# A change to a kernel

A Trainium2 kernel in raw Bass. Each change is traced through the code before it is run; then its result is given, and at the end why.

## The inputs

From the reference program:

~~~python
D_MODEL = 1024
BATCH = 1
SEQ = 512
DEPTH = 1
D_MIX = D_MODEL
D_HG = D_MIX // 2
HG_HEAD_DIM = 128
HG_HEADS = D_HG // HG_HEAD_DIM
D_RG = D_MIX - D_HG
RG_BLOCKS = 8
RG_BLOCK_DIM = D_RG // RG_BLOCKS
RG_CONV_W = 4
RG_CONV_LEFT = RG_CONV_W // 2
RG_C = 8.0
D_FF = 2816
CHUNK = 64
EPS = 1e-6
N_MOD = 9
IN_COLS = 5 * D_HG + 2 * D_RG
kernel_name = "hymba_hgrn2_rglru_macaron_adaln"
~~~

The reference program's inputs, by name, type and shape:

~~~text
x: float32 [1, 512, 1024]
c: float32 [1, 1024]
w_ada: float32 [1, 1024, 9216]
b_ada: float32 [1, 9216]
ffn1_norm: float32 [1, 1024]
ffn1_w1: float32 [1, 1024, 2816]
ffn1_w3: float32 [1, 1024, 2816]
ffn1_w2: float32 [1, 2816, 1024]
mix_norm: float32 [1, 1024]
w_in: float32 [1, 1024, 3584]
hg_lb_fwd: float32 [2, 512]
hg_lb_bwd: float32 [2, 512]
hg_out_norm: float32 [1, 128]
rg_conv_w: float32 [1, 4, 512]
rg_conv_b: float32 [1, 512]
rg_wa_fwd: float32 [1, 8, 64, 64]
rg_ba_fwd: float32 [1, 512]
rg_wx_fwd: float32 [1, 8, 64, 64]
rg_bx_fwd: float32 [1, 512]
rg_lam_fwd: float32 [1, 512]
rg_wa_bwd: float32 [1, 8, 64, 64]
rg_ba_bwd: float32 [1, 512]
rg_wx_bwd: float32 [1, 8, 64, 64]
rg_bx_bwd: float32 [1, 512]
rg_lam_bwd: float32 [1, 512]
w_out: float32 [1, 1024, 1024]
ffn2_norm: float32 [1, 1024]
ffn2_w1: float32 [1, 1024, 2816]
ffn2_w3: float32 [1, 1024, 2816]
ffn2_w2: float32 [1, 2816, 1024]
final_norm: float32 [1024]
~~~

## The kernel

This version passes the check below. Parts that the changes do not touch are left out, as marked.

~~~python
from contextlib import ExitStack
from itertools import islice
import numpy as np
import concourse.bass as bass
from concourse import mybir
F32 = mybir.dt.float32
F32R = mybir.dt.float32r
U8 = mybir.dt.uint8
ALU = mybir.AluOpType
ACT = mybir.ActivationFunctionType
P = 128
HALF = P // 2
T = 512
HT = T // 2
D = 1024
FF = 2816
KD = D // P
KF = FF // P
TC = T // P
HEADS = 4
RT = 4
N_MOD = 9
EPS = 1e-6
UNIT = KD * P
# ... lines 25 to 30 left out
PLAIN = 4
U_FFN1 = 0
U_DOWN1 = U_FFN1 + 2 * PLAIN
U_MIX = U_DOWN1 + KF
N_Z = 28
U_OUT = U_MIX + N_Z
# ... lines 37 to 40 left out
PAIRS = (KF - PLAIN) // 2
# ... lines 42 to 57 left out
DOWN_ROWS, MIX_ROWS = 40, 8
# ... lines 59 to 67 left out
def build(nc, xt, wu, ws, wada, c_rows, vecs_in, bd_in, consts_in, out):
    with ExitStack() as ctx:
        place = [nc.sbuf_base + (-nc.sbuf_base) % 64]
        def at(name, shape, dt, offset):
            n = int(np.prod(shape[1:])) * (1 if dt == U8 else 4)
            return nc.alloc_sbuf_tensor_at(name, shape, dt, offset=offset), offset + (n + 63) // 64 * 64
        def sb(name, shape, dt=F32):
            t, place[0] = at(name, shape, dt, place[0])
            return t
        def on_line(offset, phase):
            return offset + (phase - offset) % LINES
        def sem(name):
            return ctx.enter_context(nc.semaphore(name))
        x = sb("x", [P, KD, T])
        h_at = place[0]
        hhi = sb("hhi", [P, KD, T], F32R)
        hlo = sb("hlo", [P, KD, T], F32R)
# ... lines 85 to 92 left out
        whi, wlo = whiw[0][:, :, 0:UNIT], wlow[0][:, :, 0:UNIT]
        hi4, lo4 = (w[0][:, :, 0:UNIT].rearrange("p u (q n) -> p u q n", q=2) for w in (hi4w, lo4w))
        vecs = sb("vecs", [P, N_VEC])
        ident = sb("ident", [P, P])
        ones = sb("ones", [P, P])
        epst = sb("epst", [P, 1])
        cs32 = sb("cs32", [P, KD, COLUMNS])
        mods = sb("mods", [P, N_MOD * KD])
        scale = sb("scale", [P, 3 * KD])
        gates = sb("gates", [P, 3 * KD])
        rms = sb("rms", [P, TC])
        rinv = sb("rinv", [P, TC])
        tmp = sb("tmp", [P, 2, T])
        small = sb("small", [P, 136])
        sp4, nsp4 = small[:, 0:8], small[:, 8:16]
        lbm, omh = small[:, 16:24], small[:, 24:32]
# ... lines 109 to 114 stand in the diff
        raw2, off = at("raw2", [P, 2, UNIT], F32, off)
        rows, _ = at("rows", [P, 2, T], F32, off)
        sq, _ = at("sq", [P, 4, T], F32, arena + 2 * KF * T * 4)
        outt, _ = at("outt", [P, KD, T], F32, h_at)
        off = arena
        ghi2, _ = at("ghi2", [P, KF, T], F32R, off)
        forms, off = at("forms", [P, 4, 2, KD // 2 * HT], F32R, off + PLAIN * T * 4)
        xs, off = at("xs", [P, 2, T], F32, off)
        sraw_a0, off = at("sraw_a0", [P, 4, T], F32, off)
# ... lines 124 to 129 stand in the diff
        lox, off = at("lox", [P, 3, T], F32R, on_line(off, PHASE + 192))
        sraw_a = (sraw_a0, raw[:].rearrange("p u (q n) -> p (u q) n", q=2))
        sraw_b = (sraw_b0, sraw_b1)
        g2_at = on_line(off, PHASE)
        g2, off = at("g2", [P, KF, T], F32, g2_at)
        glo2, _ = at("glo2", [P, KF, T], F32R, g2_at)
        h32, t_at = at("h32", [P, KD, T], F32, g2_at + PLAIN * T * 4)
# ... lines 137 to 143 left out
        p1c, off = at("p1c", [P, 2, HT], F32, c_at)
        u2, off = at("u2", [P, HT], F32, off)
        u34, off = at("u34", [P, 2, HT], F32, off)
# ... lines 147 to 152 stand in the diff
        vn, off = at("vn", [P, TC, T], F32, off)
        pt, off = at("pt", [P, TC * TC, P], F32, off)
        w3, off = at("w3", [P, 2, 3, T], F32, off)
# ... lines 156 to 161 left out
        tot, off = at("tot", [P, 2, TC], F32, off)
        etot, off = at("etot", [P, 2, 2, TC], F32, off)
        lgend, off = at("lgend", [P, TC], F32, off)
        masks, _ = at("masks", [P, 5, 32], U8, off)
        fine, _ = at("fine", [P, TC, 32], F32, off + 192)
# ... lines 167 to 182 left out
        psum = ctx.enter_context(nc.psum_tensor("psum", [P, 8, T], F32))
        bank = [psum[:, b, :] for b in range(8)]
        def modq(q):
            return bank[6][:, 4 + 4 * q:8 + 4 * q]
# ... lines 187 to 195 stand in the diff
            return sq if n == 2 else sq2
        def half_sums(n, hf):
            return bank[6 + hf][:, 0:2]
        def half_rb(n, hf):
            return bank[6 + hf][:, 0:HT]
        def half_out(n, d, hf):
# ... lines 202 to 209 stand in the diff
            return X_AT[n] + d + 1 + 2 * hf
        def scaled(n, d):
            if n == 2 and d % 3 == 2:
                return csum[:, 0:T]
# ... lines 214 to 227 left out
        hi_done, lo_done, unit_used = sem("hi_done"), sem("lo_done"), sem("unit_used")
        ones_set, cs_done, small_done = sem("ones_set"), sem("cs_done"), sem("small_done")
        ada_added, mod_ready = sem("ada_added"), sem("mod_ready")
        cols_ready = sem("cols_ready")
        c_loaded, csr_loaded, csr_done = sem("c_loaded"), sem("csr_loaded"), sem("csr_done")
        sq_done, sq_added, sq_used = sem("sq_done"), sem("sq_added"), sem("sq_used")
# ... lines 234 to 237 left out
        silu_done, gate_prod, ghi_done, glo_done = sem("silu_done"), sem("gate_prod"), sem("ghi_done"), sem("glo_done")
        half_done, x_part = sem("half_done"), sem("x_part")
# ... lines 240 to 244 left out
        g2hi_done, g2lo_done = sem("g2hi_done"), sem("g2lo_done")
        h32_done, t32_done, fhi_done, flo_done = sem("h32_done"), sem("t32_done"), sem("fhi_done"), sem("flo_done")
        x_ready, out_ready, stored = sem("x_ready"), sem("out_ready"), sem("stored")
# ... lines 248 to 253 stand in the diff
        rg_step, rg_scanned = sem("rg_step"), sem("rg_scanned")
        clamped, k_done, ln_done = sem("clamped"), sem("k_done"), sem("ln_done")
        cum_step, cum_ready, tot_ready, etot_done = sem("cum_step"), sem("cum_ready"), sem("tot_ready"), sem("etot_done")
# ... lines 257 to 265 left out
        def mod(name, i=0, n=1):
            m = MODS.index(name) * KD + i
            return mods[:, m:m + n]
        SHIFT = ("sh1", "sh2", "sh3")
        STEPS = 4 + len(LEVELS)
        COARSE = (3, 4)
        W = 32
# ... lines 273 to 321 left out
        def _(sp_):
# ... lines 323 to 339 left out
            def unit_pair(j):
                for s in range(2):
                    sp_.wait_ge(lo_done, 2 * j + (s - 1))
# ... lines 343 to 352 left out
            for n in range(2):
# ... lines 354 to 356 left out
                if n == 0:
                    sp_.wait_ge(lo_done, 5)
# ... lines 359 to 361 left out
                sp_.wait_ge(lo_done, u_down)
# ... lines 363 to 372 left out
                for d in range(KD):
                    sp_.wait_ge(out_ready, KD * hf + d + 1)
                    sp_.dma_start(out[d * P:(d + 1) * P, cols(hf)], outt[:, d, cols(hf)]).then_inc(stored, 16)
# ... lines 376 to 381 stand in the diff
                    pool.wait_ge(sq_done, SQUARES_AT[n] + 4)
                    nc.gpsimd.tensor_tensor(sq[:, 0:2, :], sq[:, 0:2, :], sq[:, 2:4, :], ALU.add).then_inc(sq_added, 1)
                    pool.wait_ge(sq_added, ADDED_AT[n] + 1)
                    nc.gpsimd.tensor_tensor(sq[:, 0, :], sq[:, 0, :], sq[:, 1, :], ALU.add).then_inc(sq_added, 1)
# ... lines 386 to 395 stand in the diff
                               ).then_inc(sum_loaded[s], 16)
            def long_sums(j, s):
                if not (opens(j) and s == 0):
                    pool.wait_ge(slo_done, 8 * j + (4 * s - 1))
                pool.wait_ge(sum_loaded[s], 16 * j + 16)
                nc.gpsimd.tensor_tensor(xs[:, 0, :], sraw_a[s][:, 2, :], sraw_a[s][:, 0, :], ALU.add).then_inc(xs_done, 1)
                pool.wait_ge(third_loaded[s], 16 * j + 16)
                pool.wait_ge(xs_done, 4 * j + (2 * s + 1))
                nc.gpsimd.tensor_tensor(xs[:, 1, :], xs[:, 0, :], sraw_b[s][:], ALU.add).then_inc(xs_done, 1)
# ... lines 405 to 417 stand in the diff
                    pool.wait_ge(ada_added, r - 3)
                pool.dma_start(ada[r % 4][:], wada[16 + r]).then_inc(ada_loaded[r % 4], 16)
            def down_rows(n):
                pool.wait_ge(slo_done, 4 * GROUPS * (n + 1))
                pool.dma_start(csr[:], c_rows).then_inc(csr_loaded, 16)
                first, behind = (0, DOWN_ROWS) if n == 0 else (DOWN_ROWS + MIX_ROWS, 8 * (N_MOD - 2))
                for r in range(first, behind):
# ... lines 425 to 427 left out
                    if r == 28:
                        add_squares(1, 0)
            up_sums(0)
            down_rows(0)
            add_squares(1, 1)
            pool.wait_ge(unit_used, U_MIX)
            pool.wait_ge(sq_used, USED_AT[2])
# ... lines 435 to 443 left out
            for r in range(DOWN_ROWS, DOWN_ROWS + MIX_ROWS):
                load_row(r)
            for ct in range(RT):
# ... lines 447 to 454 stand in the diff
            add_squares(3, 1)
        @block.scalar
        def _(act):
            def hi(j, slot):
                act.wait_ge(raw_loaded[slot], 16 if isinstance(j, int) and j == 0 else 16 * j)
                if not (isinstance(j, int) and j == 0):
                    act.wait_ge(unit_used, 2 * j + (slot - 1))
                nc.scalar.activation(whi[:, slot, :], raw[:, slot, :], ACT.Copy).then_inc(hi_done, 1)
            def hi_u(u):
                if u < N_UNITS:
# ... lines 465 to 472 stand in the diff
            def root_half(n, hf):
                act.wait_ge(sq_used, USED_AT[n] + 3 + hf)
# ... lines 475 to 481 stand in the diff
                nc.scalar.activation(sq0[:, d, :], x[:, d, :], ACT.Square).then_inc(sq_done, 1)
            def hi_extra(slot):
                act.wait_ge(extra_loaded[slot], 16)
                nc.scalar.activation(whi2[:, slot, :], raw2[:, slot, :], ACT.Copy).then_inc(hi_done, 1)
            def h_copy(n, d):
                nc.scalar.activation(h32[:, d, :], scaled(n, d), ACT.Identity, bias=mod(SHIFT[n], d)).then_inc(h32_done, 1)
            def first_h(d):
                act.wait_ge(block_ready, 2 * (d // 2) + 1)
                act.wait_ge(htmp_done, d + 1)
                nc.scalar.activation(hhi[:, d, :], tmp[:, d % 2, :], ACT.Identity, bias=mod("sh1", d)).then_inc(hhi_done, 1)
            def rows_copy(q):
# ... lines 493 to 495 left out
                nc.scalar.activation(rows[:, q % 2, :], bank[4], ACT.Copy).then_inc(rows_copied, 1)
            def h_upper(n, d, hf=0):
                act.wait_ge(htmp_done, tile_at(n, d, hf))
                at_ = cols(hf) if n == 1 and d < 4 else slice(0, T)
                nc.scalar.activation(hhi[:, d, at_], scaled(n, d)[:, at_], ACT.Identity,
                                     bias=mod(SHIFT[n], d)).then_inc(hhi_done, 1)
            def turn(n, u):
# ... lines 503 to 512 left out
                if n == 1:
                    h_upper(n, 3, 0)
                    hi_u(u + 1)
                root_half(n, 1)
                if n == 1:
                    for d in range(KD):
                        h_upper(n, d, 1)
                        if d == 4:
                            hi_u(u + 2)
            def hi_second(slot):
                act.wait_ge(raw_loaded[slot], 32)
                act.wait_ge(unit_used, slot + 1)
                nc.scalar.activation(whi[:, slot, :], raw[:, slot, :], ACT.Copy).then_inc(hi_done, 1)
            def up_step(n, f, fp, i):
# ... lines 527 to 533 stand in the diff
                elif f:
                    hi_second(0)
                act.wait_ge(unit_used, 2 * j + 1)
                if n or f:
                    act.wait_ge(gate_prod, f + PLAIN * n)
                nc.scalar.activation(silu_of, bank[fp], ACT.Silu).then_inc(silu_done, 1)
                if is_last:
                    group_upper(PAIRS * n, 0, 0)
                    group_upper(PAIRS * n, 0, 1)
                elif not is_early:
                    hi(j + 1, 1)
                elif f:
                    hi_second(1)
                act.wait_ge(gate_prod, f + (PLAIN * n + 1))
                nc.scalar.activation(ghi2[:, f, :], g32_of, ACT.Copy).then_inc(ghi_done, 1)
            def group_upper(j, s, part):
                if opens(j) and s == 0:
                    if part < 2:
                        act.wait_ge(unit_used, DOWN_AT[j // PAIRS] - 1 + part)
                else:
                    act.wait_ge(prod_done, 14 * j + (7 * s - (5, 3, 1, 0)[part]))
                if part == 3:
                    act.wait_ge(third_loaded[s], 16 * j + 16)
                if part < 2:
                    act.wait_ge(sum_loaded[s], 16 * j + 16)
                    src, dst = sraw_a[s][:, 2 * part:2 * part + 2, :], hi4[:, part]
                elif part == 2:
                    act.wait_ge(xs_done, 4 * j + (2 * s + 2))
                    src, dst = xs[:], hix[:, 0:2, :]
                else:
                    src, dst = sraw_b[s][:], hix[:, 2, :]
                nc.scalar.activation(dst, src, ACT.Copy).then_inc(shi_done, 1)
            def first_copy(j, s):
# ... lines 567 to 569 left out
                nc.scalar.activation(p1c[:, s, :], sum_bank(0, s), ACT.Copy).then_inc(p1_copied, 1)
            def group_silu(j):
                act.wait_ge(prod_done, 14 * j + 7)
                if opens(j):
                    act.wait_ge(gate_prod, PLAIN * (j // PAIRS + 1))
                else:
                    act.wait_ge(g2_done, 2 * j)
                nc.scalar.activation(silu2[:, 0:HT], sum_bank(6, 0), ACT.Silu).then_inc(silu2_done, 1)
# ... lines 578 to 603 left out
            def ffn_up(n):
                j0 = PAIRS * n
# ... lines 606 to 683 left out
            def z_post(m):
# ... lines 685 to 692 left out
                src = z_bank(m)
# ... lines 694 to 700 left out
                else:
# ... lines 702 to 704 left out
                    slot = {"f": 0, "q": 1, "b": 2}[what]
                    nc.scalar.activation(w3[:, i % 2, slot, :], src, ACT.Tanh, scale=0.5).then_inc(z_evac, 1)
            def logs(h):
                if h:
                    act.wait_ge(cum_ready, 2 * h)
                for lane in range(2):
                    c = 4 * lane + h
                    act.wait_ge(clamped, 2 * h + lane + 1)
                    nc.scalar.activation(lg[:, 517 * lane:517 * lane + T], w3[:, h % 2, 2 * lane, :], ACT.Ln,
                                         bias=lbm[:, c:c + 1], scale=omh[:, c:c + 1]).then_inc(ln_done, 1)
                for lane in range(2):
# ... lines 716 to 718 left out
                    nc.scalar.activation(k, k, ACT.Identity, bias=omk[:, c:c + 1],
                                         scale=nomh[:, c:c + 1]).then_inc(k_done, 1)
            def gate_post(dr, ct):
# ... lines 722 to 725 left out
                nc.scalar.activation(ra[:, ct, :], bank[gate_bank(dr, ct)], ACT.Tanh, bias=half_b[:, gi:gi + 1],
                                     scale=0.5).then_inc(gate_evac, 1)
                nc.scalar.activation(ri[:, ct, :], bank[gate_bank(dr, ct) + 1], ACT.Tanh, bias=half_b[:, 8 + gi:9 + gi],
                                     scale=0.5).then_inc(gate_evac, 1)
                act.wait_ge(gate_evac, 2 * gi + 1)
                nc.scalar.activation(rt[:, ct, :], ra[:, ct, :], ACT.Tanh, bias=sp4[:, gi:gi + 1],
                                     scale=sp4[:, gi:gi + 1]).then_inc(tanh_done, 1)
# ... lines 733 to 739 left out
            def rg_exp(dr, ct):
                gi = RT * dr + ct
                act.wait_ge(tanh_done, gi + 1)
                nc.scalar.activation(ra[:, ct, :], ra[:, ct, :], ACT.Exp, bias=nsp4[:, gi:gi + 1],
                                     scale=nsp4[:, gi:gi + 1]).then_inc(a_done, 1)
# ... lines 745 to 771 left out
            def decay_far(h):
                act.wait_ge(qk_done, 10 * h + 2)
                act.wait_ge(etot_done, h + 1)
                for i, (e, lane, c, by) in enumerate(((0, 0, 3, 2), (1, 0, 0, 1), (1, 1, 0, 1), (0, 1, 3, 2))):
                    ins = nc.scalar.activation(far[:, i, :], qk[:, e, lane, c * P:(c + 1) * P], ACT.Copy,
                                               scale=etot[:, h % 2, lane, by:by + 1])
                ins.then_inc(far_done, 1)
            def block_copy(h, s):
# ... lines 780 to 782 left out
                src = score_bank(h, s)
# ... lines 784 to 787 left out
                else:
                    p4 = pt[:].rearrange("p (a b) t -> p a b t", a=TC)
                    dst = {1: p4[:, 0:2, 2:4, :], 2: p4[:, 2:4, 0:2, :], 3: pt[:, 0:16:5, :]}[s]
                    src = (src.rearrange("p (b t) -> p b t", b=4) if s == 3
# ... lines 792 to 802 left out
            def o_root(h):
                act.wait_ge(osum_done, h + 1)
                nc.scalar.activation(rms[:], sums(4), ACT.Sqrt, bias=epst[:],
                                     scale=1.0 / P).then_inc(orms_done, 1)
# ... lines 807 to 809 left out
            def y_upper(k):
# ... lines 811 to 815 left out
                src = hr[:, k, :] if k < RT else on[:, k - RT, :]
# ... lines 817 to 839 left out
            for r in range(HEADS):
# ... lines 841 to 849 left out
                for g, steps in enumerate(STEPS_AT[r == 3]):
# ... lines 851 to 891 left out
                    if r == 3:
                        if g and g % 2 == 0:
                            hi_u(U_OUT + g // 2 + 1)
                        if g == 1:
                            y_upper(2)
                            y_upper(3)
                        if g == 2:
                            y_upper(4)
# ... lines 900 to 918 stand in the diff
        def _(dve):
            def lo(j, slot):
                dve.wait_ge(hi_done, 2 * j + (slot + 1))
                nc.vector.tensor_tensor(wlo[:, slot, :], raw[:, slot, :], whi[:, slot, :],
                                        ALU.subtract).then_inc(lo_done, 1)
            def lo_u(u):
                if u < N_UNITS:
                    lo(u // 2, u % 2)
            def ada_row(r):
# ... lines 928 to 930 left out
                if k == 0 and r:
                    dve.wait_ge(mod_ready, r // 8)
                nc.vector.tensor_tensor_reduce(ada[r % 4][:], ada[r % 4][:], csr[:], 1.0, 0.0, ALU.mult, ALU.add,
                                               modt[:, k:k + 1]).then_inc(ada_added, 1)
                if k == 7:
                    j = r // 8 + 2
                    dve.wait_ge(ada_added, r + 1)
                    nc.vector.tensor_tensor(mods[:, 8 * j:8 * j + 8], modt[:],
                                            vecs[:, 8 * j + VEC["b_ada"]:8 * j + VEC["b_ada"] + 8], ALU.add).then_inc(mod_ready, 1)
            def add_first_squares(i):
                dve.wait_ge(sq_done, 4 * i + 4)
                a = 4 * i
                nc.vector.tensor_tensor(sq0[:, a:a + 2, :], sq0[:, a:a + 2, :], sq0[:, a + 2:a + 4, :], ALU.add
                                        ).then_inc(sq_added, 1)
                dve.wait_ge(sq_added, 2 * i + 1)
                nc.vector.tensor_tensor(sq0[:, a, :], sq0[:, a, :], sq0[:, a + 1, :], ALU.add).then_inc(sq_added, 1)
            def rows_add(q):
                dve.wait_ge(rows_done, 2 * q + 2)
                dve.wait_ge(rows_copied, q + 1)
                nc.vector.tensor_tensor(rows[:, q % 2, :], rows[:, q % 2, :], bank[5], ALU.add).then_inc(rows_added, 1)
# ... lines 951 to 957 left out
            def block_columns(q):
                if q == LAST:
                    dve.wait_ge(late_added, 4)
                    src = modt[:, 0:4]
                else:
                    dve.wait_ge(block_summed, q + 1)
                    src = modq(q)
# ... lines 965 to 979 left out
            def first_lower(d):
                dve.wait_ge(hhi_done, d + 1)
                nc.vector.scalar_tensor_tensor(hlo[:, d, :], tmp[:, d % 2, :], mod("sh1", d), hhi[:, d, :], ALU.add,
                                               ALU.subtract).then_inc(hlo_done, 1)
            def lower_extra(slot):
                dve.wait_ge(hi_done, 3 + slot)
                nc.vector.tensor_tensor(wlo2[:, slot, :], raw2[:, slot, :], whi2[:, slot, :], ALU.subtract
                                        ).then_inc(lo_done, 1)
# ... lines 988 to 993 left out
            def h_scaled(n, d, hf=0):
# ... lines 995 to 1000 left out
                elif n != 2 and d >= 2:
                    dve.wait_ge(hlo_done, tile_at(n, d - 2, 1 if d >= 4 else hf))
                by = scale[:, KD * n + d:KD * n + d + 1]
                if n == 2:
                    nc.vector.scalar_tensor_tensor(scaled(n, d), x[:, d, :], by, rb(n), ALU.mult, ALU.mult
                                                   ).then_inc(htmp_done, 1)
                elif d >= 4:
                    two = [t.rearrange("p (h t) -> p h t", h=2) for t in (tmp[:, d % 2, :], x[:, d, :])]
                    nc.vector.scalar_tensor_tensor(two[0], two[1], by, psum[:, 6:8, 0:HT], ALU.mult, ALU.mult
                                                   ).then_inc(htmp_done, 1)
# ... lines 1011 to 1016 stand in the diff
                nc.vector.scalar_tensor_tensor(hlo[:, d, at_], scaled(n, d)[:, at_], mod(SHIFT[n], d), hhi[:, d, at_], ALU.add,
                                               ALU.subtract).then_inc(hlo_done, 1)
            def first_turn(u):
# ... lines 1020 to 1025 left out
                lo_u(u)
# ... lines 1027 to 1034 left out
                lo_u(u + 1)
                for d in range(KD + 1):
                    if d == 6:
                        lo_u(u + 2)
                    if d < KD:
                        h_scaled(1, d, 1)
                    if d:
                        h_lower(1, d - 1, 1)
            def up_step(n, f, fp, i):
# ... lines 1044 to 1051 stand in the diff
                dve.wait_ge(silu_done, f + (PLAIN * n + 1))
                if after_first:
                    dve.wait_ge(glo_done, f + PLAIN * n)
                nc.vector.tensor_tensor(g32_of, silu_of, bank[2 + fp], ALU.mult).then_inc(gate_prod, 1)
                if is_last:
                    group_lower(PAIRS * n, 0, 1)
                elif after_first:
                    lo(j + 1, 1)
                dve.wait_ge(ghi_done, f + (PLAIN * n + 1))
                nc.vector.tensor_tensor(glo2[:, f, :], g32_of, ghi2[:, f, :], ALU.subtract).then_inc(glo_done, 1)
            def update(n, d, src):
                if n == 1:
                    dve.wait_ge(unit_used, U_OUT + max(OUT_BLOCKS.index((KD - 1, d)) // 8 + 1, 5 + (d > 1)))
                else:
                    dve.wait_ge(unit_used, DOWN_AT[n // 2] + HALF_UNITS
                                + (0 if d < 4 else PAIR_UNITS + d - 3))
                nc.vector.scalar_tensor_tensor(x[:, d, :], src, gates[:, KD * n + d:KD * n + d + 1], x[:, d, :],
                                               ALU.mult, ALU.add).then_inc(x_ready, 1)
            def update_part(n, d):
                dve.wait_ge(unit_used, DOWN_AT[n // 2] + HALF_UNITS + PAIR_UNITS)
                nc.vector.scalar_tensor_tensor(x[:, d, :], bank[d - 4], gates[:, KD * n + d:KD * n + d + 1], x[:, d, :],
                                               ALU.mult, ALU.add).then_inc(x_part, 1)
            def update_half(n, d, hf):
                if hf == 0:
                    dve.wait_ge(half_done, n + d - 5)
                else:
                    dve.wait_ge(unit_used, DOWN_AT[n // 2] + HALF_UNITS + PAIR_UNITS + d - 3)
                dve.wait_ge(x_part, n + d - 5)
                nc.vector.scalar_tensor_tensor(x[:, d, cols(hf)], half_out(n + 1, d, hf), gates[:, KD * n + d:KD * n + d + 1],
                                               x[:, d, cols(hf)], ALU.mult, ALU.add).then_inc(x_ready, 1)
            def gate_columns(n):
                dve.wait_ge(mod_ready, (1, 4, 7)[n])
                nc.vector.tensor_scalar(gates[:, KD * n:KD * n + KD], mod(("g1", "g2", "g3")[n], 0, KD), (0.5, 1.0, 0.5)[n], None,
                                        ALU.mult).then_inc(cols_ready, 1)
            def scale_columns(n):
                dve.wait_ge(mod_ready, (3, 6)[n - 1])
# ... lines 1088 to 1120 left out
            def group_lower(j, s, part):
# ... lines 1122 to 1124 left out
                if part < 2:
                    src, up, dst = sraw_a[s][:, 2 * part:2 * part + 2, :], hi4[:, part], lo4[:, part]
                elif part == 2:
                    src, up, dst = xs[:], hix[:, 0:2, :], lox[:, 0:2, :]
                else:
                    src, up, dst = sraw_b[s][:], hix[:, 2, :], lox[:, 2, :]
# ... lines 1131 to 1165 left out
            def token_sum(i, a, b):
                f, t = FORM_ORDER[i]
                dst = t32[:, t, :].rearrange("p (k t) -> p k t", t=HT)
# ... lines 1169 to 1203 left out
            def ffn_up(n):
                j0 = PAIRS * n
# ... lines 1206 to 1297 left out
            def convolve(ct):
                dve.wait_ge(z_evac, ct + 1)
                dve.wait_ge(rxp_zero, 2)
                for j in range(4):
                    tap = vec("conv_w", 4 * j + ct)
                    src = rxp[:, ct, j:j + T]
# ... lines 1304 to 1333 left out
            def z_post(m):
                what, i = Z_UNITS[m]
                lo_u(U_MIX + m + 2)
                if what in "qg":
                    dst = w3[:, i % 2, 1, :] if what == "q" else sg[:, i, :]
# ... lines 1339 to 1407 left out
            def mask_in_block(h, s):
# ... lines 1409 to 1411 left out
                src = score_bank(h, s)[:, 0:TC * W].rearrange("p (b t) -> p b t", b=TC)
# ... lines 1413 to 1435 left out
            def y_lower(k):
                dve.wait_ge(yhi_done, k + 1)
                src = hr[:, k, :] if k < RT else on[:, k - RT, :]
# ... lines 1439 to 1467 left out
            for r in range(HEADS):
# ... lines 1469 to 1543 left out
                else:
                    o_norm(2)
                    lo_u(U_OUT + 4)
            y_lower(6)
            rms_inverse(3, orms_done, orinv_done)
# ... lines 1549 to 1561 stand in the diff
                if d < KD:
# ... lines 1563 to 1568 stand in the diff
                if d == 0:
                    dve.wait_ge(rb_done, ROOTS_AT[3] + hf + 1)
                nc.vector.scalar_tensor_tensor(outt[:, d, cols(hf)], x[:, d, cols(hf)], vec("norm3", d), half_rb(3, hf),
# ... lines 1572 to 1585 left out
        def _(pe):
            def three(dst, slot, col, rhi, rlo, start, stop, up=whi, low=wlo):
                a, b = up[:, slot, col:col + P], low[:, slot, col:col + P]
                nc.tensor.matmul(dst, a, rhi, start=start, stop=False)
                nc.tensor.matmul(dst, a, rlo, start=False, stop=False)
# ... lines 1591 to 1606 stand in the diff
                for s in range(2):
                    pe.wait_ge(lo_done, 2 * j + (s + 1))
                    if not (isinstance(f, int) and f < 2) or n:
                        pe.wait_ge((silu_done, gate_prod)[s], f + (PLAIN * n - 1))
                    for k in range(KD):
                        ins = three(bank[2 * s + fp], s, k * P, hhi[:, k, :], hlo[:, k, :], k == 0, k == KD - 1)
                    ins.then_inc(unit_used, 1)
            def down_unit(n, half, slot, rhs, first, last, wait_for):
                wait_for()
                for t in range(2):
                    rhi, rlo = rhs(t)
                    for d in range(4):
                        ins = three(bank[(4, 0)[half] + d], slot, (4 * t + d) * P, rhi, rlo, first and t == 0,
                                    last and t == 1 and (half == 0 or d >= 2))
                ins.then_inc(unit_used, 1)
            def rhs_of(n, k):
                return lambda t: tuple(g[:, bass.ds(k + t, 1), :].rearrange("p a t -> p (a t)") for g in (ghi2, glo2))
            def product(j, s, i):
                first = opens(j)
                if i == 0:
                    if not first:
                        pe.wait_ge((silu2_done, g2_done)[s], 2 * j - 1)
                    elif s:
                        pe.wait_ge(gate_prod, PLAIN * (j // PAIRS + 1))
# ... lines 1631 to 1638 left out
                if i == 4 and first and s == 0:
                    pe.wait_ge(gate_prod, PLAIN * (j // PAIRS + 1))
# ... lines 1641 to 1644 left out
                dst = sum_bank(i, s)
# ... lines 1646 to 1663 left out
            def ffn_down(n):
                u0 = DOWN_AT[n]
                behind = PAIRS * (n + 1)
# ... lines 1667 to 1677 left out
                def wait_second():
                    pe.wait_ge(lo_done, u + 1)
                    pe.wait_ge(g2_done, 2 * behind)
                down_unit(n, 1, u % 2, rhs_of(n, 0), True, False, wait_second)
                with pe.Fori(0, (PAIR_UNITS - 3) // 2) as i:
                    for s in range(2):
                        v = u + 1 + s
                        def wait_in(v=v):
                            pe.wait_ge(lo_done, 2 * i + (v + 1))
                        down_unit(n, 1, v % 2, rhs_of(n, 4 * i + (2 + 2 * s)), False, False, wait_in)
                for s in range(2):
                    v = u0 + HALF_UNITS + PAIR_UNITS - 2 + s
                    def wait_pair(v=v):
                        pe.wait_ge(lo_done, v + 1)
# ... lines 1692 to 1695 left out
                def last_blocks(d, hf, ks):
                    v = unit_of(d)
                    if (d, hf) == (7, 1):
                        pe.wait_ge(x_ready, x_at(norm, 6))
# ... lines 1700 to 1703 left out
                for d in (4, 5):
                    pe.wait_ge(lo_done, unit_of(d) + 1)
                    for k in range(8):
                        rhi, rlo = rhs_of(n, KF - 8 + k)(0)
                        ins = three(bank[d - 4], unit_of(d) % 2, k * P, rhi, rlo, False, k == 7)
                    ins.then_inc(unit_used, 1)
                    if d == 4:
                        norm_sums(norm, 0)
                for d in (6, 7):
                    pe.wait_ge(lo_done, unit_of(d) + 1)
                    last_blocks(d, 0, range(8)).then_inc(half_done, 1)
                    if d == 7:
                        norm_sums(norm, 1)
                last_blocks(6, 1, range(4))
                half_sums_of(norm, 0)
                last_blocks(6, 1, range(4, 8)).then_inc(unit_used, 1)
# ... lines 1720 to 1739 stand in the diff
                for slot in (2, 3):
                    for c in (2 * hf, 2 * hf + 1):
                        ins = nc.tensor.matmul(half_sums(n, hf)[:, c % 2:c % 2 + 1], squares(n)[:, slot, c * P:(c + 1) * P], ones[:, 0:1],
                                               start=False, stop=(slot == 3), skip_group_check=True)
                ins.then_inc(sq_used, 1)
# ... lines 1745 to 1751 left out
            def keep_busy(b, n):
                for _ in range(n):
                    nc.tensor.matmul(bank[b][:, 0:P], ident[:], ones[:], start=True, stop=True)
# ... lines 1755 to 1759 left out
            def norm_rb(n):
                pe.wait_ge(rinv_done, ROOTS_AT[n] + 1)
                spread_roots(rb(n)).then_inc(rb_done, 1)
# ... lines 1763 to 1832 left out
            def z_half(m, part, hf=0):
# ... lines 1834 to 1837 left out
                if what == "v":
# ... lines 1839 to 1841 left out
                    for c in range(TC) if i >= 2 else (2 * hf, 2 * hf + 1):
                        dst, cc = bank[V_BANK[c]], slice(c * P, (c + 1) * P)
# ... lines 1844 to 1860 left out
            def gate_sums(dr, ct):
# ... lines 1862 to 1869 left out
                for w in range(2):
                    for a in (0, HALF):
                        b = a if w == 0 else HALF - a
                        src = (xc[:, ct, :], xsw[:, gi % 2, :])[w]
# ... lines 1874 to 1876 left out
            def scores(h, s):
# ... lines 1878 to 1884 left out
                dst = score_bank(h, s)
# ... lines 1886 to 1939 left out
            def out_blocks(first, behind):
                for n in range(first, behind):
                    k, o = OUT_BLOCKS[n]
                    u = U_OUT + n // 8
                    if n % 8 == 0:
                        pe.wait_ge(lo_done, u + 1)
                    if n == OUT_BLOCKS.index((0, 6)):
                        pe.wait_ge(on_done, HEADS)
                    if n == 0:
                        pe.wait_ge(z_evac, EVACS[-1])
                        pe.wait_ge(gate_evac, 16)
                    if n == OUT_BLOCKS.index((0, 4)):
                        evac_wait(pe, 3, STEPS - 1)
                    if o == 0:
                        pe.wait_ge(y_ready, k + 1)
                    ins = three(bank[o], u % 2, n % 8 * P, yhi[:, k, :], ylo[:, k, :], k == 0, k == KD - 1)
                    if n % 8 == 7:
                        ins.then_inc(unit_used, 1)
# ... lines 1958 to 1991 left out
            o_rb(2)
            pv(3)
            out_blocks(24, 26)
# ... lines 1995 to 2009 stand in the diff
            half_sums_of(3, 1)
            keep_busy(2, 4)
            half_rb_of(3, 1)
# ... lines 2013 to 2019 left out
def _quarters(w):
    b = w[:, PLAIN * P:].reshape(2, KD // 2, P, PAIRS, 2, P).transpose(3, 4, 0, 2, 1, 5).reshape(PAIRS, 2, 2, P, T)
# ... lines 2022 to 2081 left out
~~~

## The check

Each version is built for the chip and then run in the instruction-level simulator with its race detector on. The run must end, and the outputs must be finite and agree with the reference within bounds. A version can fail by a data race, a semaphore race, a deadlock, NaN or inf, wrong values, a read of memory that it has not written, or a refusal by the build. The simulator fills memory that was never written with NaN and refuses most reads of bytes that still belong to an earlier tile.

## Change 1, to the kernel above

~~~diff
--- before.py
+++ after.py
@@ -109,6 +109,9 @@
         nomh, omk = small[:, 120:128], small[:, 128:136]
         half_b, half_gain = small[:, 56:72], small[:, 72:73]
         modt = sb("modt", [P, KD])
+        sh_parts = sb("sh_parts", [P, KD, 2], F32R)
+        sh_pair = sb("sh_pair", [P, 2, 2])
+        sh_sum = sb("sh_sum", [P, 2])
         arena = on_line(place[0], PHASE)
         off = arena
         early, off = at("early", [P, BLOCKS, KD, T], F32, off)
@@ -124,6 +127,7 @@
         sraw_b0, off = at("sraw_b0", [P, T], F32, off)
         sraw_b1, off = at("sraw_b1", [P, T], F32, off)
         csr, _ = at("csr", [P, D], F32, off - 4 * D)
+        uhi, ulo = (at(f"u{part}", [P, KD, T], F32R, arena + (PLAIN + KD * p) * T * 4)[0] for p, part in enumerate(("hi", "lo")))
         ada = tuple(at(f"ada{i}", [P, D], F32, a)[0] for i, a in
                     enumerate((off - 12 * D, off - 8 * D, off, off + 4 * D)))
         hix, off = at("hix", [P, 3, T], F32R, on_line(off, PHASE + 64))
@@ -147,6 +151,8 @@
         csum, off = at("csum", [P, 2 * T], F32, off)
         silu2, off = at("silu2", [P, 2 * T], F32, off)
         silu_of, g32_of = silu2[:, 0:T], csum[:, 0:T]
+        third_of = p1c[:].rearrange("p u t -> p (u t)")
+        rb_sb = csum[:, T:2 * T]
         yhi, _ = at("yhi", [P, KD, T], F32R, h_at)
         ylo, _ = at("ylo", [P, KD, T], F32R, h_at + KD * T * 4)
         off = arena
@@ -187,9 +193,9 @@
         def of_block(t, q):
             return t[:, 0:2 * KD].rearrange("p (m d) -> p m d", m=2)[:, :, 2 * q:2 * q + 2]
         def sums(n):
-            return bank[(6, 7, 0, 7, 7)[n]][:, 0:TC]
+            return bank[(6, 7, 4, 7, 7)[n]][:, 0:TC]
         def rb(n):
-            return bank[(7, 7, 1, 7, 7)[n]]
+            return bank[(7, 7, 5, 7, 7)[n]]
         def cols(hf):
             return slice(hf * HT, hf * HT + HT)
         def squares(n):
@@ -202,8 +208,10 @@
             return bank[(4, 5, 3, 4)[2 * hf + d - 6]][:, 0:HT]
         V_BANK = (2, 5, 3, 4)
         SQUARES_AT = (0, 8, 18, 26)
-        ADDED_AT = (0, 4, 7, 11)
-        USED_AT = (0, 3, 7, 10)
+        ADDED_AT = (0, 4, 7, 13)
+        USED_AT = (0, 3, 7, 8)
+        SLOT2 = (0, 1, 2, 3, 2, 3, 1, 3)
+        FREED2 = (0, 0, 0, 0, 1, 1, 2, 3)
         ROOTS_AT = (0, 1, 3, 4)
         X_AT = (0, 0, 10, 18)
         def x_at(n, d, hf=0):
@@ -248,6 +256,10 @@
         masks_set = sem("masks_set")
         v_copied, z_evac, rxp_zero = sem("v_copied"), sem("z_evac"), sem("rxp_zero")
         conv_step, xc_ready = sem("conv_step"), sem("xc_ready")
+        uhi_done, ulo_done = sem("uhi_done"), sem("ulo_done")
+        sh_hi_done, sh_lo_done, sh_multiplied = sem("sh_hi_done"), sem("sh_lo_done"), sem("sh_multiplied")
+        sh_copied, sh_added, first_scaled = sem("sh_copied"), sem("sh_added"), sem("first_scaled")
+        rb_copied = sem("rb_copied")
         xsw_loaded = [sem(f"xsw_loaded{i}") for i in range(2)]
         gates_summed, gate_evac, tanh_done, a_done = sem("gates_summed"), sem("gate_evac"), sem("tanh_done"), sem("a_done")
         a2_done, one_a2, root_done = sem("a2_done"), sem("one_a2"), sem("root_done")
@@ -376,6 +388,13 @@
             sp_.wait_ge(stored, 16 * 2 * KD)
         @block.gpsimd
         def _(pool):
+            def add_third_squares():
+                for i, (dst, src, behind) in enumerate(((slice(0, 2), slice(2, 4), 4), (0, 1, 4), (2, 3, 6), (0, 2, 6),
+                                                        (0, 1, 7), (0, 3, 8))):
+                    pool.wait_ge(sq_done, SQUARES_AT[2] + behind)
+                    if i:
+                        pool.wait_ge(sq_added, ADDED_AT[2] + i)
+                    nc.gpsimd.tensor_tensor(sq[:, dst, :], sq[:, dst, :], sq[:, src, :], ALU.add).then_inc(sq_added, 1)
             def add_squares(n, part):
                 sq = squares(n)
                 if part == 0:
@@ -386,10 +405,6 @@
                 else:
                     pool.wait_ge(sq_done, SQUARES_AT[n] + 6)
                     nc.gpsimd.tensor_tensor(sq[:, 0, :], sq[:, 0, :], sq[:, 1, :], ALU.add).then_inc(sq_added, 1)
-                    if n == 2:
-                        pool.wait_ge(sq_done, SQUARES_AT[n] + 7)
-                        pool.wait_ge(sq_added, ADDED_AT[n] + 3)
-                        nc.gpsimd.tensor_tensor(sq[:, 0, :], sq[:, 0, :], sq[:, 2, :], ALU.add).then_inc(sq_added, 1)
             def add_fourth(j, s):
                 pool.wait_ge(base_loaded[s], 32 * j + 32)
                 pool.dma_start(sraw_a[s][:, 1:3, :], twice(quarter(j, s, 3)), accum_op=ALU.add
@@ -405,13 +420,13 @@
             def up_sums(n):
                 j0 = PAIRS * n
                 add_fourth(j0, 0)
+                long_sums(j0, 0)
                 add_fourth(j0, 1)
-                long_sums(j0, 0)
                 with pool.Fori(j0, j0 + PAIRS - 1) as j:
+                    long_sums(j, 1)
                     add_fourth(j + 1, 0)
-                    long_sums(j, 1)
+                    long_sums(j + 1, 0)
                     add_fourth(j + 1, 1)
-                    long_sums(j + 1, 0)
                 long_sums(j0 + PAIRS - 1, 1)
             def load_row(r):
                 if r % (DOWN_ROWS + MIX_ROWS) >= 4:
@@ -447,8 +462,7 @@
                 square_a(0, ct)
             for ct in range(RT):
                 square_a(1, ct)
-            add_squares(2, 0)
-            add_squares(2, 1)
+            add_third_squares()
             up_sums(1)
             down_rows(1)
             add_squares(3, 0)
@@ -465,8 +479,19 @@
                     hi(u // 2, u % 2)
             def square(n, d):
                 act.wait_ge(x_ready, x_at(n, d))
-                act.wait_ge(sq_used, USED_AT[n] + (d >= 4))
-                nc.scalar.activation(squares(n)[:, d % 4, :], x[:, d, :], ACT.Square).then_inc(sq_done, 1)
+                if n == 2 and d >= 4:
+                    act.wait_ge(sq_added, ADDED_AT[n] + FREED2[d])
+                else:
+                    act.wait_ge(sq_used, USED_AT[n] + (d >= 4))
+                slot = SLOT2[d] if n == 2 else d % 4
+                nc.scalar.activation(squares(n)[:, slot, :], x[:, d, :], ACT.Square).then_inc(sq_done, 1)
+            def u_upper(d):
+                act.wait_ge(x_ready, x_at(2, d))
+                nc.scalar.activation(uhi[:, d, :], x[:, d, :], ACT.Copy, scale=scale[:, 2 * KD + d:2 * KD + d + 1]
+                                     ).then_inc(uhi_done, 1)
+            def shift_upper():
+                act.wait_ge(mod_ready, 5)
+                nc.scalar.activation(sh_parts[:, :, 0], mod("sh3", 0, KD), ACT.Copy).then_inc(sh_hi_done, 1)
             def square_half(n, d, hf):
                 act.wait_ge(x_ready, x_at(n, d, hf))
                 nc.scalar.activation(squares(n)[:, d % 4, cols(hf)], x[:, d, cols(hf)], ACT.Square).then_inc(sq_done, 1)
@@ -475,7 +500,7 @@
                 nc.scalar.activation(rms[:, 2 * hf:2 * hf + 2], half_sums(n, hf), ACT.Sqrt, bias=epst[:],
                                      scale=1.0 / D).then_inc(rms_done, 1)
             def root(n):
-                act.wait_ge(sq_used, USED_AT[n] + 3)
+                act.wait_ge(sq_used, USED_AT[n] + (1 if n == 2 else 3))
                 nc.scalar.activation(rms[:], sums(n), ACT.Sqrt, bias=epst[:], scale=1.0 / D).then_inc(rms_done, 1)
             def first_square(d):
                 act.wait_ge(x_loaded[d // 2], 16)
@@ -527,7 +552,15 @@
                 j = (U_FFN1, U_FFN2)[n] // 2 + 2 * i + fp
                 is_early = n == 0 and f < 2
                 is_last = f == PLAIN - 1
-                if is_last:
+                if n and f == 0:
+                    act.wait_ge(first_scaled, 1)
+                    act.wait_ge(sh_added, 1)
+                    nc.scalar.activation(silu_of, silu_of, ACT.Silu, bias=sh_sum[:, 0:1]).then_inc(silu_done, 1)
+                    hi(j + 2, 0)
+                    act.wait_ge(gate_prod, PLAIN + 1)
+                    nc.scalar.activation(ghi2[:, f, :], g32_of, ACT.Copy).then_inc(ghi_done, 1)
+                    return
+                if is_last or n and f == 1:
                     pass
                 elif not is_early:
                     hi(j + 1, 0)
@@ -900,19 +933,24 @@
                             y_upper(5)
             o_copy(3)
             y_upper(6)
+            shift_upper()
             o_root(3)
             hi_u(U_OUT + 5)
             y_upper(7)
             for d in range(KD):
                 if d in (0, 2, 4):
                     hi_u(U_OUT + 6 + d // 2)
-                if d == KD - 1:
-                    hi_u(U_OUT + 9)
+                u_upper(d)
                 square(2, d)
+            hi_u(U_OUT + 9)
             root(2)
+            hi_u(U_OUT + 10)
             for d in range(KD):
                 h_upper(2, d)
                 h_copy(2, d)
+                if d == 4:
+                    hi_u(U_OUT + 11)
+            nc.scalar.activation(rb_sb, rb(2), ACT.Copy).then_inc(rb_copied, 1)
             ffn_up(1)
             ffn_down(1)
         @block.vector
@@ -1011,6 +1049,14 @@
                 else:
                     nc.vector.scalar_tensor_tensor(tmp[:, d % 2, cols(hf)], x[:, d, cols(hf)], by, half_rb(n, hf), ALU.mult,
                                                    ALU.mult).then_inc(htmp_done, 1)
+            def u_lower(d):
+                dve.wait_ge(uhi_done, d + 1)
+                nc.vector.scalar_tensor_tensor(ulo[:, d, :], x[:, d, :], scale[:, 2 * KD + d:2 * KD + d + 1], uhi[:, d, :], ALU.mult,
+                                               ALU.subtract).then_inc(ulo_done, 1)
+            def shift_lower():
+                dve.wait_ge(sh_hi_done, 1)
+                nc.vector.tensor_tensor(sh_parts[:, :, 1], mod("sh3", 0, KD), sh_parts[:, :, 0], ALU.subtract
+                                        ).then_inc(sh_lo_done, 1)
             def h_lower(n, d, hf=0):
                 dve.wait_ge(hhi_done, tile_at(n, d, hf))
                 at_ = cols(hf) if n == 1 and d < 4 else slice(0, T)
@@ -1044,8 +1090,27 @@
                 j = (U_FFN1, U_FFN2)[n] // 2 + 2 * i + fp
                 after_first = n or f
                 is_last = f == PLAIN - 1
+                if n and f == 0:
+                    dve.wait_ge(sh_multiplied, 2)
+                    nc.vector.tensor_copy(sh_pair[:], psum[:, 6:8, 0:2]).then_inc(sh_copied, 1)
+                    dve.wait_ge(rb_copied, 1)
+                    nc.vector.tensor_tensor(silu_of, rb_sb, bank[0], ALU.mult).then_inc(first_scaled, 1)
+                    dve.wait_ge(sh_copied, 1)
+                    nc.vector.tensor_tensor(sh_sum[:], sh_pair[:, :, 0], sh_pair[:, :, 1], ALU.add).then_inc(sh_added, 1)
+                    nc.vector.tensor_tensor(third_of, rb_sb, bank[2], ALU.mult).then_inc(first_scaled, 1)
+                    dve.wait_ge(first_scaled, 2)
+                    dve.wait_ge(sh_added, 1)
+                    dve.wait_ge(silu_done, PLAIN + 1)
+                    nc.vector.scalar_tensor_tensor(g32_of, third_of, sh_sum[:, 1:2], silu_of, ALU.add, ALU.mult
+                                                   ).then_inc(gate_prod, 1)
+                    lo(j + 2, 0)
+                    dve.wait_ge(ghi_done, PLAIN + 1)
+                    nc.vector.tensor_tensor(glo2[:, f, :], g32_of, ghi2[:, f, :], ALU.subtract).then_inc(glo_done, 1)
+                    return
                 if is_last:
                     group_lower(PAIRS * n, 0, 0)
+                elif n and f == 1:
+                    pass
                 elif after_first:
                     lo(j + 1, 0)
                 dve.wait_ge(unit_used, 2 * j + 2)
@@ -1549,13 +1614,19 @@
             o_norm(3)
             lo_u(U_OUT + 5)
             y_lower(7)
+            shift_lower()
             gate_columns(1)
             scale_columns(2)
             dve.wait_ge(cols_ready, 4)
             for d in range(KD):
                 if d in (0, 4, 7):
                     lo_u(U_OUT + (6 if d == 0 else 7 if d == 4 else 8))
+                if d == KD - 1:
+                    u_lower(d - 1)
                 update(1, d, bank[d])
+                if 0 < d < KD - 1:
+                    u_lower(d - 1)
+            u_lower(KD - 1)
             lo_u(U_OUT + 9)
             rms_inverse(2, rms_done, rinv_done, ROOTS_AT[2])
             for d in range(KD + 1):
@@ -1563,6 +1634,8 @@
                     h_scaled(2, d)
                 if d:
                     h_lower(2, d - 1)
+                if d in (2, 6):
+                    lo_u(U_OUT + 10 + d // 4)
             ffn_up(1)
             ffn_down(1)
             def final(d, hf):
@@ -1591,16 +1664,35 @@
                 return nc.tensor.matmul(dst, b, rhi, start=False, stop=stop)
             def up_step(n, f, fp, i):
                 j = (U_FFN1, U_FFN2)[n] // 2 + 2 * i + fp
-                if isinstance(f, int) and f == 0:
-                    for t in range(KD + 2):
-                        for s, k in ((0, t), (1, t - 2)):
+                if n and f == 0:
+                    for s in range(2):
+                        pe.wait_ge(lo_done, 2 * j + 1 + s)
+                        for k in range(KD):
+                            if s == 0:
+                                if k == KD - 1:
+                                    third_norm_sums()
+                                pe.wait_ge(ulo_done, k + 1)
+                            three(bank[2 * s], s, k * P, uhi[:, k, :], ulo[:, k, :], k == 0, k == KD - 1)
+                        pe.wait_ge(sh_lo_done, 1)
+                        for k in range(KD):
+                            nc.tensor.matmul(bank[6 + s][:, 0:2], whi[:, s, k * P:k * P + P], sh_parts[:, k, :], start=k == 0,
+                                             stop=False)
+                            ins = nc.tensor.matmul(bank[6 + s][:, 0:2], wlo[:, s, k * P:k * P + P], sh_parts[:, k, :], start=False,
+                                                   stop=k == KD - 1)
+                        ins.then_inc(unit_used, 1)
+                        if s == 0:
+                            norm_rb(2)
+                    return
+                if n and f == 1:
+                    for t in range(KD + 4):
+                        for s, k in ((0, t), (1, t - 4)):
                             if not 0 <= k < KD:
                                 continue
                             if k == 0:
                                 pe.wait_ge(lo_done, 2 * j + 1 + s)
                             if s == 0:
                                 pe.wait_ge(hlo_done, tile_at(2, k, 0))
-                            ins = three(bank[2 * s], s, k * P, hhi[:, k, :], hlo[:, k, :], k == 0, k == KD - 1)
+                            ins = three(bank[2 * s + 1], s, k * P, hhi[:, k, :], hlo[:, k, :], k == 0, k == KD - 1)
                             if k == KD - 1:
                                 ins.then_inc(unit_used, 1)
                     return
@@ -1720,20 +1812,21 @@
                 last_blocks(7, 1, range(2))
                 half_rb_of(norm, 0)
                 last_blocks(7, 1, range(2, 8)).then_inc(unit_used, 1)
+            def third_norm_sums():
+                pe.wait_ge(sq_added, ADDED_AT[2] + 6)
+                for c in range(TC):
+                    ins = nc.tensor.matmul(sums(2)[:, c:c + 1], sq[:, 0, c * P:(c + 1) * P], ones[:, 0:1], start=(c == 0),
+                                           stop=True, skip_group_check=True)
+                ins.then_inc(sq_used, 1)
             def norm_sums(n, part):
                 if part == 0:
                     pe.wait_ge(x_ready, x_at(n, 3))
-                    if n != 2:
-                        pe.wait_ge(x_part, n + 1)
-                if part < 2:
-                    pe.wait_ge(sq_added, ADDED_AT[n] + 2 + (2 if n == 2 else 1) * part)
-                else:
-                    pe.wait_ge(sq_done, SQUARES_AT[n] + 8)
+                    pe.wait_ge(x_part, n + 1)
+                pe.wait_ge(sq_added, ADDED_AT[n] + 2 + part)
                 for c in range(TC):
-                    dst = sums(2)[:, c:c + 1] if n == 2 else half_sums(n, c // 2)[:, c % 2:c % 2 + 1]
-                    ins = nc.tensor.matmul(dst, squares(n)[:, (0, 0, 3)[part], c * P:(c + 1) * P], ones[:, 0:1],
-                                           start=(part == 0 and c % (4 if n == 2 else 2) == 0), stop=(part == 2),
-                                           skip_group_check=True)
+                    dst = half_sums(n, c // 2)[:, c % 2:c % 2 + 1]
+                    ins = nc.tensor.matmul(dst, squares(n)[:, 0, c * P:(c + 1) * P], ones[:, 0:1],
+                                           start=(part == 0 and c % 2 == 0), stop=False, skip_group_check=True)
                 ins.then_inc(sq_used, 1)
             def half_sums_of(n, hf):
                 pe.wait_ge(sq_done, SQUARES_AT[n] + 8 + 2 * hf)
@@ -1995,15 +2088,7 @@
             o_sums(3)
             out_blocks(26, 28)
             o_rb(3)
-            out_blocks(28, 58)
-            norm_sums(2, 0)
-            out_blocks(58, 64)
-            norm_sums(2, 1)
-            keep_busy(2, 3)
-            norm_sums(2, 2)
-            keep_busy(2, 3)
-            norm_rb(2)
-            keep_busy(2, 11)
+            out_blocks(28, 64)
             ffn_up(1)
             ffn_down(1)
             keep_busy(2, 4)
~~~

### Trace

1. The diff, hunk by hunk.
 - Allocation: sh_parts [P,8,2], sh_pair [P,2,2] and sh_sum [P,2] go in before the arena.
 - Views: uhi/ulo sit at arena + 8192 and arena + 24576; third_of overlays p1c, and rb_sb is csum[T:2T].
 - PSUM: sums(2) moves from bank 0 to bank 4, rb(2) from bank 1 to bank 5.
 - Constants: ADDED_AT[3] 11 to 13, USED_AT[3] 10 to 8; SLOT2 and FREED2 are new.
 - Semaphores: uhi_done, ulo_done, sh_hi_done, sh_lo_done, sh_multiplied, sh_copied, sh_added, first_scaled, rb_copied.
 - GpSimd: six-step add_third_squares; up_sums is reordered.
 - ScalarE: square slots, u_upper, shift_upper, root threshold, up_step (1,0), the rb copy, and moved hi_u calls.
 - VectorE: u_lower, shift_lower, up_step (1,0), and moved lo_u calls.
 - TensorE: up_step (1,0) and (1,1), third_norm_sums, norm_sums without the n == 2 path, and a shorter tail after out_blocks.

2. Space. The new tiles are 64, 16 and 8 bytes, each rounded to 64, so 192 bytes before the line rounding of the arena. The total cannot be formed from the printed lines, and the growth is small.

3. uhi/ulo range. uhi is KD*T*4 = 16384 bytes from arena + 8192 to arena + 24576; ulo runs on to arena + 40960. forms is 4*2*1024*4 = 32768 bytes from arena + 8192, so the pair lies exactly on forms. In the mixer layout vn takes arena to +8192, pt to +16384 and w3 to +28672. Could uhi[0] be written while pv(3) still reads pt? u_upper(0) waits `x_ready`, raised by update(1,0), which waits on `unit_used` of an out unit. pv(3) stands before `out_blocks(24, 26)` on TensorE, and the Trainium skill's page on the TensorE states that MATMULs complete in program order. That closes pt. Buffers from +28672 on are in left-out lines.

4. Third norm's squares. SQUARES_AT[2] = 18, ADDED_AT[2] = 7. Add 0 waits sq_done 22, folding slots 2,3 into 0,1, and raises sq_added to 8. Square 4 waits 7 + 1 = 8 and writes slot 2; square 5 writes slot 3 under the same wait. Add 1 waits sq_done 22 and sq_added 8, folds slot 1 into 0, giving 9. Square 6 waits 9 and writes slot 1. Add 2 waits sq_done 24 and folds 3 into 2, giving 10. Square 7 waits 10 and writes slot 3. Adds 3, 4 and 5 wait sq_done 24, 25 and 26, ending at 13. Does square 7 wait on an add that needs square 7? No: add 2 needs only six squares.

5. Totals. Six adds make 7 + 6 = 13 = ADDED_AT[3]. One increment from third_norm_sums makes 7 + 1 = 8 = USED_AT[3], and root(2) waits USED_AT[2] + 1 = 8. These agree.

6. PSUM of the new norm. third_norm_sums waits sq_added 13, which needs all eight squares and thus all eight updates, so bank[4] has been read by update(1,4) before sums(2) overwrites it. bank[5] is likewise free for rb(2). Bank 0 for the f = 0 product is gated by `pe.wait_ge(ulo_done, k + 1)`: at k = 0, u_lower(0) follows update(1,0) on VectorE. Banks 2 and 6 are touched only after ulo_done 8, issued after update(1,7). No overlap is seen.

7. u_upper and u_lower. For d = 0, VectorE runs update(1,0); at d = 1, update(1,1) then u_lower(0), waiting uhi_done 1, which ScalarE raises from x_ready alone. At d = 7, u_lower(6) precedes update(1,7); it needs uhi_done 7, and ScalarE has passed square(2,5) by then, which needs sq_added 8, from four squares. After the loop u_lower(7) runs. Scale columns come from `scale_columns(2)` behind `dve.wait_ge(cols_ready, 4)`, before the first update. No cycle here.

8. Shift parts. shift_upper writes sh_parts[:, :, 0] after mod_ready 5 and raises sh_hi_done; shift_lower waits it, writes column 1 and raises sh_lo_done. TensorE waits sh_lo_done 1 before reading. Both columns are written under that name before their first read.

9. The semaphores of up_step (1,0), one by one. VectorE opens its branch with `dve.wait_ge(sh_multiplied, 2)`. Which instruction increments it? The natural producer is the shift product on TensorE. There, for s = 0 and s = 1, the wlo matmul at k = 7 is `ins`, and the closing line is `ins.then_inc(unit_used, 1)`. That gives two increments of unit_used and none of sh_multiplied. The producers of the other new semaphores in the diff raise uhi_done, sh_hi_done, ulo_done, sh_lo_done, sh_copied, first_scaled, sh_added and rb_copied. The name sh_multiplied occurs only in its creation and in this wait. It is new with this change, so no untouched left-out line can raise it.

10. Followed by the machine. The semaphore stays at 0 and the threshold is 2. VectorE never issues the sh_pair copy, nor the first_scaled products. ScalarE reaches `act.wait_ge(first_scaled, 1)` in its (1,0) branch and stops. TensorE can pass f = 0: its `unit_used` increments do not depend on these, but norm_rb(2) and the f = 1 products lead on to waits on `silu_done`/`gate_prod` that VectorE must feed. GpSimd's sums lean on slo_done from VectorE, and SP's stores on out_ready. Everything ends blocked.

11. Does something earlier on VectorE stall or race first? rms_inverse(2) needs rms_done from root(2), which needs sq_used 8, which step 5 reaches. The h_scaled loop waits rb_done from norm_rb(2), issued by TensorE after its s = 0 pass, whose lo_done and sh_lo_done producers stand earlier on VectorE. So VectorE reaches the wait. rb_sb (csum[T:2T]) does not touch scaled(2,d), which uses csum[0:T].

12. up_sums reorder. For the first trip the order is add_fourth(j0,0), long_sums(j0,0), add_fourth(j0,1), then long_sums(j,1), add_fourth(j+1,0), long_sums(j+1,0), add_fourth(j+1,1); the sets per step stay the same and only the interleaving moves. The slo_done gates are partly in left-out lines. This does not change step 9.

13. Weighing. The unraised sh_multiplied is certain on every schedule, since no increment exists anywhere; nothing on the printed path gives an earlier race or bad read. The forecast is that the kernel stops for ever in the second FFN's first up step, found as a deadlock.

Verdict before the run: it deadlocks (chance of passing: 2 in 100).

### Result

The version deadlocked.

~~~text
DeadlockException: Deadlock detected!
simulate(): machine quiescent with 9 timeline(s) still parked — deadlock:
  The program has branches, so an instruction said to be still to come may never run.
  Core 0: DVE is stuck at I-3607 (TensorCopy, kernel.py:1095): sh_multiplied (Sem199) is 0 and must be >= 2. Nothing found on this core adds to it.
  Core 0: PE is stuck at I-7322 (EventSemaphore, just before kernel.py:1662): lo_done (Sem138) is 70 and must be >= 71. DVE I-3618 (TensorTensor, kernel.py:960) would add 1, but comes 6 instructions after I-3607, where DVE is stuck; 25 more instructions would add to it.
  Core 0: ACT is stuck at I-1831 (EventSemaphore, just before kernel.py:558): first_scaled (Sem202) is 0 and must be >= 1. DVE I-3609 (TensorTensor, kernel.py:1097) would add 1, but comes 1 instruction after I-3607, where DVE is stuck; 1 more instruction would add to it.
  Core 0: PL is stuck at I-655 (DMACopy, kernel.py:410): base_loaded1 (Sem167) is 288 and must be >= 320. SP I-297 (DMACopy, kernel.py:361) would add 16, but comes 4 instructions after I-291, where SP is stuck; 3 more instructions would add to it.
  Core 0: SP is stuck at I-291 (DMACopy, kernel.py:355): lo_done (Sem138) is 70 and must be >= 71. DVE I-3618 (TensorTensor, kernel.py:960) would add 1, but comes 6 instructions after I-3607, where DVE is stuck; 25 more i
~~~

## Trying a fix

Step 9 found this fault: VectorE's wait at line 1095 needs sh_multiplied at 2, the message reads 0 and finds nothing that adds to it. ScalarE's first_scaled and lo_done 70 of 71 for TensorE and SP follow behind that one wait.

~~~diff
--- before.py
+++ after.py
@@ -258,5 +258,5 @@
         conv_step, xc_ready = sem("conv_step"), sem("xc_ready")
         uhi_done, ulo_done = sem("uhi_done"), sem("ulo_done")
-        sh_hi_done, sh_lo_done, sh_multiplied = sem("sh_hi_done"), sem("sh_lo_done"), sem("sh_multiplied")
+        sh_hi_done, sh_lo_done = sem("sh_hi_done"), sem("sh_lo_done")
         sh_copied, sh_added, first_scaled = sem("sh_copied"), sem("sh_added"), sem("first_scaled")
         rb_copied = sem("rb_copied")
@@ -1092,5 +1092,5 @@
                 is_last = f == PLAIN - 1
                 if n and f == 0:
-                    dve.wait_ge(sh_multiplied, 2)
+                    dve.wait_ge(unit_used, 2 * j + 2)
                     nc.vector.tensor_copy(sh_pair[:], psum[:, 6:8, 0:2]).then_inc(sh_copied, 1)
                     dve.wait_ge(rb_copied, 1)
~~~

TensorE raises unit_used to 2 * j + 2 on the last shift matmul of s = 1, after both bank products and both shift products, so the wait covers banks 0, 2, 6 and 7. The general path of up_step waits for the same count. Later increments come from TensorE in order. The remaining risk is a second fault behind the stop, in the second FFN or its reordered sums; the printed counts show none. Chance of passing: 86 in 100.

The patched version passed the check.

The run confirms that this wait alone held the program: the message's other stops went with it, and the simulator showed no second fault, though the patched version was not run on a chip. The patch cures the fault, since the count comes with the completion of the last shift matmul. It gives up only a semaphore name, and no overlap: the first thing the branch reads is the result of both shift products, and the last matmul of the second one raises the unit count. The printed lines show no other place to mend.

## Why change 1 failed

A wait whose threshold no increment reaches never ends. The code and the message settle this, and the Trainium skill's page on hangs names unsatisfiable semaphore waits as a cause. Before the change this step took the general path of up_step, whose wait on the unit count had a producer on TensorE. The new branch returns before that wait. A chip would hang too (not run).

The trace in hindsight. The forecast was right. Step 9 decided it: one creation, one wait, no increment.

Step 11 says "scaled(2,d), which uses csum[0:T]". The code returns `csum[:, 0:T]` only for `d % 3 == 2`, so d = 2 and 5; the other tiles lie in a left-out line.

Step 10 was loose on where the engines stop. The message has PE waiting for lo_done, not for silu_done or gate_prod, though VectorE feeds it too. GpSimd stops at base_loaded1 and SP at lo_done, not at slo_done and out_ready.

Steps 3 and 12 rested partly on left-out lines. The patched version keeps the uhi/ulo placement and the up_sums order, so the simulator accepts both there.

To carry over. When a change adds a semaphore, find the `then_inc` that names it and count its increments up to the wait's threshold; here the producing matmul raised `unit_used` instead.
